# A change to a kernel

A Trainium2 kernel in Tile. Each change is traced through the code before it is run; then its result is given, and at the end why.

## The inputs

From the reference program:

~~~python
D_MODEL = 1024
BATCH = 1
SEQ = 512
DEPTH = 2
GRID_W = 64
CTX_LEN = 256
NORM_EPS = 1e-6
N_MOD = 6
MASK_VALUE = -1e30
POOL_WINDOWS = (2, 4, 8, 16)
N_POOL_GROUPS = len(POOL_WINDOWS)
POOL_GROUP_DIM = D_MODEL // 8
D_POOL = N_POOL_GROUPS * POOL_GROUP_DIM
HEAD_DIM = 64
N_Q_HEADS = D_MODEL // 128
N_KV_HEADS = N_Q_HEADS // 4
GQA_GROUP = N_Q_HEADS // N_KV_HEADS
D_ATTN = N_Q_HEADS * HEAD_DIM
D_KV = N_KV_HEADS * HEAD_DIM
WINDOW = 128
ATTN_BLOCK = 128
ROPE_THETA = 10000.0
ROPE_AXIS_DIM = HEAD_DIM // 2
ROPE_FREQS = ROPE_AXIS_DIM // 2
CHUNK = 128
N_SG_GROUPS = 4
D_SG = D_MODEL // 2
SG_GROUP_DIM = D_SG // N_SG_GROUPS
N_BRANCHES = 3
OFF_Q = D_POOL
OFF_K = OFF_Q + D_ATTN
OFF_V = OFF_K + D_KV
OFF_U = OFF_V + D_KV
OFF_SV = OFF_U + D_SG
OFF_GATE = OFF_SV + D_SG
D_IN = OFF_GATE + N_BRANCHES * D_MODEL
D_FF = -(-8 * D_MODEL // (3 * 256)) * 256
kernel_name = 'hybrid_pool_swa_gmlp_dit'
_drawn_inputs = setup_inputs
def setup_inputs(seed: int = 0) -> dict:
    key = jax.random.key(seed)
    ks = jax.random.split(key, 24)
    f32 = jnp.float32
    def nrm(k, shape, scale):
        return jax.random.normal(k, shape, f32) * scale
    def gain(k, shape):
        return 1.0 + 0.02 * jax.random.normal(k, shape, f32)
    return {
        'x': nrm(ks[0], (BATCH, SEQ, D_MODEL), 1.0),
        'c': nrm(ks[1], (BATCH, D_MODEL), 1.0),
        'ctx': nrm(ks[2], (BATCH, CTX_LEN, D_MODEL), 1.0),
        'c_ctx': nrm(ks[3], (D_MODEL,), 1.0),
        'w_mod': nrm(ks[4], (DEPTH, D_MODEL, N_MOD * D_MODEL), 0.5 * D_MODEL ** -0.5),
        'b_mod': nrm(ks[5], (DEPTH, N_MOD * D_MODEL), 0.02),
        'norm1_gain': gain(ks[6], (DEPTH, D_MODEL)),
        'norm2_gain': gain(ks[7], (DEPTH, D_MODEL)),
        'w_in': nrm(ks[8], (DEPTH, D_MODEL, D_IN), D_MODEL ** -0.5),
        'w_pool': nrm(ks[9], (DEPTH, N_POOL_GROUPS, POOL_GROUP_DIM, POOL_GROUP_DIM), POOL_GROUP_DIM ** -0.5),
        'pool_scale': gain(ks[10], (DEPTH, D_POOL)),
        'attn_sink': nrm(ks[11], (DEPTH, N_Q_HEADS), 0.5),
        'sg_v_gain': gain(ks[12], (DEPTH, D_SG)),
        'w_spatial': nrm(ks[13], (DEPTH, N_SG_GROUPS, CHUNK, CHUNK), CHUNK ** -0.5),
        'b_spatial': gain(ks[14], (DEPTH, N_SG_GROUPS, CHUNK)),
        'w_br_pool': nrm(ks[15], (DEPTH, D_POOL, D_MODEL), D_POOL ** -0.5),
        'w_br_attn': nrm(ks[16], (DEPTH, D_ATTN, D_MODEL), D_ATTN ** -0.5),
        'w_br_sg': nrm(ks[17], (DEPTH, D_SG, D_MODEL), D_SG ** -0.5),
        'w_out': nrm(ks[18], (DEPTH, D_MODEL, D_MODEL), D_MODEL ** -0.5),
        'w_ffn_in': nrm(ks[19], (DEPTH, D_MODEL, 2 * D_FF), D_MODEL ** -0.5),
        'w_ffn_out': nrm(ks[20], (DEPTH, D_FF, D_MODEL), D_FF ** -0.5),
        'final_gain': gain(ks[21], (D_MODEL,)),
    }
def setup_inputs(seed=0):
    import zlib
    import numpy as np
    out = dict(_drawn_inputs(seed))
    spreads = {}
    factors = {'ctx': 3.536,
     'norm1_gain': 7.299,
     'norm2_gain': 6.701,
     'pool_scale': 8.0,
     'attn_sink': 8.0,
     'sg_v_gain': 8.0,
     'b_spatial': 8.0,
     'final_gain': 2.746}
    for name, (base, spread) in spreads.items():
        noise = np.random.default_rng([zlib.crc32(name.encode()), seed]).standard_normal(out[name].shape)
        drawn = base * np.exp(spread * noise) if base else spread * noise
        out[name] = __import__('jax').numpy.asarray(drawn.astype(out[name].dtype))
    for name, factor in factors.items():
        out[name] = (out[name] * factor).astype(out[name].dtype)
    return out
~~~

## The kernel

This version passes the check below. Parts that the changes do not touch are left out, as marked.

~~~python
import math
from contextlib import ExitStack
import concourse.bass as bass
import concourse.tile as tile
from concourse import mybir
from concourse.masks import make_identity
from concourse._compat import with_exitstack
F32 = mybir.dt.float32
F32R = mybir.dt.float32r
BF16 = mybir.dt.bfloat16
AF = mybir.ActivationFunctionType
ALU = mybir.AluOpType
AX = mybir.AxisListType
P = 128
D = 1024
KT = D // P
SEQ = 512
CTX = 256
DEPTH = 2
EPS = 1e-6
GRID_W = 64
HD = 64
NQ = 8
OFF_Q, OFF_K, OFF_V, OFF_U, OFF_SV, OFF_GATE = 512, 1024, 1152, 1280, 1792, 2304
DFF = 2816
NF = DFF // P
FCH = 4
NEG = -1.0e30
class Stream:
    def __init__(self, name, t0, T, r):
        self.name, self.t0, self.T, self.r = name, t0, T, r
        self.NB = T // P
    @property
    def cols(self):
        return slice(self.t0, self.t0 + self.T)
@with_exitstack
def hybrid_dit_kernel(ctx, tc, I, out):
# ... lines 38 to 53 stand in the diff
    NT = CTX + SEQ
# ... lines 55 to 61 stand in the diff
    identb = cst.tile([P, P], BF16, name="identb")
    V.tensor_copy(identb, ident)
    ones = cst.tile([P, P], F32, name="ones")
    V.memset(ones, 1.0)
    half_neg = cst.tile([P, 8], F32, name="half_neg")
    V.memset(half_neg, -0.5)
    maskp = cst.tile([P, P], BF16, name="maskp")
    maskn = cst.tile([P, P], BF16, name="maskn")
    for m, sgn in ((maskp, 1), (maskn, -1)):
        G.memset(m, 0.0)
        G.affine_select(out=m, in_=m, compare_op=ALU.is_ge, fill=NEG, base=0,
                        pattern=[[sgn, P]], channel_multiplier=-sgn)
    cosT = cst.tile([P, SEQ], F32, name="cosT")
    sinT = cst.tile([P, SEQ], F32, name="sinT")
    edge = cst.tile([P, 4, 2, 8], F32, name="edge")
    rowsA = cst.tile([64, P], F32, name="rowsA")
    rowsB = cst.tile([96, P], F32, name="rowsB")
    R_C, R_CC, R_N1, R_N2, R_PS, R_SG = 0, 8, 16, 32, 48, 56
    for r0, src in ((R_C, I["c"].rearrange("b (a p) -> (b a) p", p=P)),
                    (R_CC, I["c_ctx"].rearrange("(a p) -> a p", p=P)),
                    (R_N1, I["norm1_gain"].rearrange("l (a p) -> (l a) p", p=P)),
                    (R_N2, I["norm2_gain"].rearrange("l (a p) -> (l a) p", p=P)),
                    (R_PS, I["pool_scale"].rearrange("l (a p) -> (l a) p", p=P)),
                    (R_SG, I["sg_v_gain"].rearrange("l (a p) -> (l a) p", p=P))):
        n = src.shape[0]
        nc.scalar.dma_start(rowsA[r0:r0 + n, :], src)
    nc.scalar.dma_start(rowsB, I["b_mod"].rearrange("l (a p) -> (l a) p", p=P))
    X = cst.tile([P, KT, NT], F32, name="X")
    ssx = cst.tile([P, NT // P], F32, name="ssx")
    xin = {}
    for s in (SC, SX):
        src = I["ctx"] if s is SC else I["x"]
        for b2 in range(s.T // 256):
            xt = act.tile([P, 2, D], F32, tag="S8", name=f"xin_{s.name}{b2}")
            nc.scalar.dma_start(xt, src[0, b2 * 256:(b2 + 1) * 256, :].rearrange("(b p) d -> p b d", p=P))
            for b in range(2):
                xin[s.t0 // P + b2 * 2 + b] = xt[:, b, :]
    colsA = cst.tile([P, 64], F32, name="colsA")
    colsB = cst.tile([P, 96], F32, name="colsB")
    for rows, cols, n in ((rowsA, colsA, 64), (rowsB, colsB, 96)):
        ps = pmain("ps_rows")
        T_.transpose(ps[:, :n], rows, ident[:n, :n])
        V.tensor_copy(cols, ps[:, :n])
    scv = cst.tile([P, KT, 32], F32, name="scv")
    V.memset(scv, 0.0)
    for r in range(2):
        S.activation(scv[:, :, r], colsA[:, r * 8:r * 8 + 8], AF.Silu)
    sink_b = cst.tile([P, DEPTH * NQ], F32, name="sink_b")
    nsink_b = cst.tile([P, DEPTH * NQ], F32, name="nsink_b")
    for b in range(NT // P):
        junk = act.tile([P, D], F32, tag="S8", name=f"junk{b}")
        S.activation(junk, xin[b], AF.Square, accum_out=ssx[:, b:b + 1])
        for k4 in range(2):
            ps = pmain(f"ps_xt{b}_{k4}")
            for k in range(4):
                T_.transpose(ps[:, k * P:(k + 1) * P], xin[b][:, (k4 * 4 + k) * P:(k4 * 4 + k + 1) * P], ident)
            V.tensor_copy(X[:, k4 * 4:k4 * 4 + 4, b * P:(b + 1) * P], ps.rearrange("p (k t) -> p k t", k=4))
    modv, A1, A2 = {}, {}, {}
    for l in range(DEPTH):
# ... lines 121 to 128 stand in the diff
            mv = raw.rearrange("p (t j c) -> p j t c", j=4, c=32)
# ... lines 130 to 135 stand in the diff
                        mT.rearrange("p (t c) -> p t c", c=32)[:, :, 0:2],
                        colsB[:, l * 48 + q * 16:l * 48 + (q + 1) * 16].unsqueeze(2).to_broadcast([P, 16, 2]),
                        ALU.add)
        if q == 0 or q == 2:
            dst, o, rg = (A1[l], 8, R_N1) if q == 0 else (A2[l], 32, R_N2)
# ... lines 141 to 146 stand in the diff
        S.activation(wh, raw_ap, AF.Copy)
        V.tensor_tensor(wl, raw_ap, wh.bitcast(F32), ALU.subtract)
        return wh, wl
    def units(src, kt, nm):
        n = src.shape[1]
        per = 2048 // kt
        un = 1024 // kt
        for c0 in range(0, n, per):
            w = min(per, n - c0)
            raw = rawp.tile([P, kt, w], F32, tag="raw", name=f"raw_{nm}_{c0}")
            nc.sync.dma_start(raw, src[:, c0:c0 + w].rearrange("(k p) n -> p k n", p=P))
            for u0 in range(0, w, un):
                uw = min(un, w - u0)
                wh, wl = split_unit(raw[:, :, u0:u0 + uw], kt, uw, f"{nm}_{c0}_{u0}")
# ... lines 161 to 173 stand in the diff
                m = min(per, n - a)
                t = act.tile([P, m, T], F32R, tag="S8", name=f"{nm}{x}{a}")
                lst += [t[:, i, :] for i in range(m)]
        return H, L
    def split_act(H, L, src):
        S.activation(H, src, AF.Copy)
        V.tensor_tensor(L, src, H.bitcast(F32), ALU.subtract)
    def act_tile(n, T, nm, dt=F32):
        return act.tile([P, n, T], dt, tag="S8", name=nm)
    def rstd(ss_ap, nb, nm, div):
        v = sml.tile([P, 8], F32, tag="rv", name=f"v_{nm}")[:, :nb]
        V.tensor_scalar(v, ss_ap, 1.0 / div, EPS, ALU.mult, ALU.add)
        rs = sml.tile([P, 8], F32, tag="rs", name=f"rs_{nm}")[:, :nb]
        G.tensor_tensor(rs, v, half_neg[:, :nb], ALU.pow)
        return rs
    def rstd_cols(s, ss, nm):
        rs = rstd(ss, s.NB, nm, D)
        dg = t2(f"dg_{nm}", s.T)
        V.tensor_tensor(dg.rearrange("p (b t) -> p b t", t=P),
                        ident.unsqueeze(1).to_broadcast([P, s.NB, P]),
                        rs.unsqueeze(2).to_broadcast([P, s.NB, P]), ALU.mult)
        ps = pmain(f"ps_rb_{nm}")
        T_.matmul(ps[:, :s.T], ones, dg, start=True, stop=True)
        rb = t2(f"rb_{nm}", s.T)
        V.tensor_copy(rb, ps[:, :s.T])
        return rb
# ... lines 200 to 206 stand in the diff
        H, L = pair_tiles(KT, s.T, nm)
        for k in range(KT):
            t = t2(f"t_{nm}{k}", s.T)
            V.tensor_tensor(t, X[:, k, s.cols], rb, ALU.mult)
# ... lines 211 to 224 stand in the diff
        sw = t2(f"sw_{nm}")
        V.stream_shuffle(sw, ps, shuf)
        G.tensor_tensor(sw, sw, sinT, ALU.mult)
        V.tensor_tensor(dst, ps, cosT, ALU.mult)
        V.tensor_tensor(dst, dst, sw, ALU.add)
# ... lines 230 to 236 stand in the diff
        else:
            S.activation(k, ps, AF.Copy)
        kh = t2(f"kh{l}{s.name}", s.T, F32R)
# ... lines 240 to 259 stand in the diff
            q = t2(f"q{nm}", s.T)
            if rot:
                rope(ps, q, f"q{nm}")
            else:
                S.activation(q, ps, AF.Copy)
# ... lines 265 to 423 stand in the diff
                pg = pmain(f"pg{nm0}{br}{n}")[:, :s.T]
# ... lines 425 to 430 stand in the diff
                    V.scalar_tensor_tensor(yacc[n], tg, 1.0, pb, ALU.add, ALU.mult)
                else:
                    V.scalar_tensor_tensor(tg, tg, 1.0, pb, ALU.add, ALU.mult)
                    if bi == 1:
                        G.tensor_tensor(yacc[n], yacc[n], tg, ALU.add)
                    else:
                        if n % per == 0:
                            for x in range(2):
                                t = act.tile([P, per, s.T], F32R, tag="S8", name=f"yo{nm0}{n}{x}")
                                yo[x].extend(t[:, i, :] for i in range(per))
# ... lines 441 to 513 stand in the diff
    ssf = cst.tile([P, 4, KT], F32, name="ssf")
    def last_tile(s, n):
        ps = pmain(f"ps_yt{n}")
        for b in range(4):
            T_.transpose(ps[:, b * P:(b + 1) * P], X[:, n, CTX + b * P:CTX + (b + 1) * P], ident)
        for b in range(4):
            junk = t2(f"jf{n}{b}", P)
            S.activation(junk, ps[:, b * P:(b + 1) * P], AF.Square, accum_out=ssf[:, b, n:n + 1])
# ... lines 522 to 528 stand in the diff
    for b in range(4):
        y = yt[b // 2][:, b % 2, :]
        if b % 2:
            S.activation(y, y, AF.Copy, scale=rs[:, b:b + 1])
        else:
            V.tensor_scalar(y, y, rs[:, b:b + 1], None, ALU.mult)
        (nc.sync if b % 2 else nc.scalar).dma_start(out[0, b * P:(b + 1) * P, :], y)
_INS = ["x", "c", "ctx", "c_ctx", "w_mod", "b_mod", "norm1_gain", "norm2_gain", "w_in", "w_pool", "pool_scale",
        "attn_sink", "sg_v_gain", "w_spatial", "b_spatial", "w_br_pool", "w_br_attn", "w_br_sg", "w_out",
        "w_ffn_in", "w_ffn_out", "final_gain"]
def _shape_constants():
    import numpy as np
    nf = HD // 4
    inv = np.float32(10000.0) ** (-np.arange(nf, dtype=np.float32) / np.float32(nf))
    t = np.arange(SEQ)
    ang = {0: (t // GRID_W).astype(np.float32)[:, None] * inv[None, :],
           1: (t % GRID_W).astype(np.float32)[:, None] * inv[None, :]}
    cos = np.zeros((P, SEQ), np.float32)
    sin = np.zeros((P, SEQ), np.float32)
    for p in range(P):
        a = ang[(p // 32) % 2][:, p % 16]
        cos[p] = np.cos(a)
        sin[p] = np.sin(a) * (-1.0 if p % 32 < 16 else 1.0)
    edge = np.ones((4, 2, 8), np.float32)
    for g in range(4):
        h = 1 << g
        for j in range(8):
            edge[g, 0, j] = 2 * h / min(2 * h, j + h)
            edge[g, 1, j] = 2 * h / min(2 * h, 8 - j + h)
    return {"cos": cos, "sin": sin, "edge": np.ascontiguousarray(np.broadcast_to(edge.reshape(1, 64), (P, 64)))}
# ... lines 559 to 574 left out
~~~

## The check

Each version is built for the chip and then run in the instruction-level simulator with its race detector on. The run must end, and the outputs must be finite and agree with the reference within bounds. A version can fail by a data race, a semaphore race, a deadlock, NaN or inf, wrong values, a read of memory that it has not written, or a refusal by the build. The simulator fills memory that was never written with NaN and refuses most reads of bytes that still belong to an earlier tile. Tile gives a tile its slot at its first write; tiles of one tag take their slots in the order in which the code first writes them, while other ready work may be reordered; a deadlock over slots is found when the kernel is built.

## Change 1, to the kernel above

~~~diff
--- before.py
+++ after.py
@@ -38,16 +38,14 @@
     nc = tc.nc
     V, S, G, T_ = nc.vector, nc.scalar, nc.gpsimd, nc.tensor
     cst = ctx.enter_context(tc.tile_pool(name="cst", bufs=1))
-    lay = ctx.enter_context(tc.tile_pool(name="lay", bufs=1))
     rawp = ctx.enter_context(tc.tile_pool(name="rawp", bufs=2))
     hlp = ctx.enter_context(tc.tile_pool(name="hlp", bufs=3))
     act = ctx.enter_context(tc.tile_pool(name="act", bufs=11))
-    tmp = ctx.enter_context(tc.tile_pool(name="tmp", bufs=6))
+    tmp = ctx.enter_context(tc.tile_pool(name="tmp", bufs=8))
     att = ctx.enter_context(tc.tile_pool(name="att", bufs=2))
     sml = ctx.enter_context(tc.tile_pool(name="sml", bufs=4))
     ps_m = ctx.enter_context(tc.tile_pool(name="ps_m", bufs=3, space=bass.MemoryType.PSUM))
-    ps_s = ctx.enter_context(tc.tile_pool(name="ps_s", bufs=1, space=bass.MemoryType.PSUM))
-    ps_t = ctx.enter_context(tc.tile_pool(name="ps_t", bufs=1, space=bass.MemoryType.PSUM))
+    ps_s = ctx.enter_context(tc.tile_pool(name="ps_s", bufs=2, space=bass.MemoryType.PSUM))
     ps_y = ctx.enter_context(tc.tile_pool(name="ps_y", bufs=1, space=bass.MemoryType.PSUM))
     SC = Stream("c", 0, CTX, 1)
     SX = Stream("x", CTX, SEQ, 0)
@@ -55,7 +53,7 @@
     def pmain(nm):
         return ps_m.tile([P, 512], F32, tag="pm", name=nm)
     def t2(nm, n=512, dt=F32):
-        t = tmp.tile([P, 512], dt, tag="t2", name=nm)
+        t = tmp.tile([P, 528], dt, tag="t2", name=nm)
         return t[:, :n]
     ident = cst.tile([P, P], F32, name="ident")
     make_identity(nc, ident)
@@ -121,8 +119,8 @@
         modv[l] = cst.tile([P, 48, 2], F32, name=f"modv{l}")
         A1[l] = cst.tile([P, KT, 2], F32, name=f"A1_{l}")
         A2[l] = cst.tile([P, KT, 2], F32, name=f"A2_{l}")
-    def emit_mod(l, q):
-        ps = pmain(f"ps_mod{l}{q}")
+    def mod_steps(l, q):
+        ps = ps_y.tile([P, 512], F32, tag="py", name=f"ps_mod{l}{q}")
         for k in range(KT):
             raw = rawp.tile([P, 2048], F32, tag="raw", name=f"wm{l}{q}{k}")
             nc.sync.dma_start(raw, I["w_mod"][l, k * P:(k + 1) * P, q * 2048:(q + 1) * 2048])
@@ -130,6 +128,7 @@
             for j in range(4):
                 T_.matmul(ps[32 * j:32 * j + 32, :].rearrange("p (t c) -> p t c", c=32),
                           scv[:, k, :], mv[:, j], start=(k == 0), stop=(k == KT - 1))
+            yield
         mT = t2(f"mT{l}{q}")
         V.transpose(mT, ps)
         V.tensor_tensor(modv[l][:, q * 16:(q + 1) * 16, :],
@@ -141,6 +140,19 @@
             V.scalar_tensor_tensor(dst, modv[l][:, o:o + 8, :], 1.0,
                                    colsA[:, rg + l * 8:rg + l * 8 + 8].unsqueeze(2).to_broadcast([P, 8, 2]),
                                    ALU.add, ALU.mult)
+    class Filler:
+        def __init__(self):
+            self.gens = []
+        def add(self, gen):
+            self.gens.append(gen)
+        def tick(self):
+            for g in list(self.gens):
+                if next(g, self) is self:
+                    self.gens.remove(g)
+        def drain(self):
+            while self.gens:
+                self.tick()
+    fill = Filler()
     def split_unit(raw_ap, kt, n, nm):
         wh = hlp.tile([P, kt, n], F32R, tag="WH", name=f"wh_{nm}")
         wl = hlp.tile([P, kt, n], F32R, tag="WL", name=f"wl_{nm}")
@@ -161,13 +173,18 @@
                 for j in range(0, uw, P):
                     yield wh[:, :, j:j + P], wl[:, :, j:j + P]
     def gemm(ps, w, kt, H, L):
-        wh, wl = w
+        gemms([(ps, w)], kt, H, L)
+    def gemms(pw, kt, H, L):
         for k in range(kt):
-            T_.matmul(ps, wh[:, k, :], H[k], start=(k == 0), stop=False)
-            T_.matmul(ps, wh[:, k, :], L[k], start=False, stop=False)
-            T_.matmul(ps, wl[:, k, :], H[k], start=False, stop=(k == kt - 1))
+            for ps, (wh, wl) in pw:
+                T_.matmul(ps, wh[:, k, :], H[k], start=(k == 0), stop=False)
+                T_.matmul(ps, wh[:, k, :], L[k], start=False, stop=False)
+                T_.matmul(ps, wl[:, k, :], H[k], start=False, stop=(k == kt - 1))
     def pair_tiles(n, T, nm):
         per = 2048 // T
+        if 2 * n <= per:
+            t = act.tile([P, 2, n, T], F32R, tag="S8", name=f"{nm}hl")
+            return [t[:, 0, i, :] for i in range(n)], [t[:, 1, i, :] for i in range(n)]
         H, L = [], []
         for lst, x in ((H, "h"), (L, "l")):
             for a in range(0, n, per):
@@ -200,7 +217,8 @@
     def token_ss(s, acc, nm):
         ps = pmain(f"ps_ss_{nm}")
         for b in range(s.NB):
-            T_.matmul(ps[:, b:b + 1], acc[:, b * P:(b + 1) * P], ones[:, 0:1], start=True, stop=True)
+            for i, a in enumerate(acc):
+                T_.matmul(ps[:, b:b + 1], a[:, b * P:(b + 1) * P], ones[:, 0:1], start=(i == 0), stop=(i == len(acc) - 1))
         return ps[:, :s.NB]
     def modulated(s, ss, A, Sh, nm):
         rb = rstd_cols(s, ss, nm)
@@ -211,14 +229,14 @@
             V.tensor_scalar(t, t, A[:, k, s.r:s.r + 1], Sh[:, k, s.r:s.r + 1], ALU.mult, ALU.add)
             split_act(H[k], L[k], t)
         return H, L
-    def add_square(s, k, acc, nm):
-        if k == 0:
-            S.activation(acc, X[:, k, s.cols], AF.Square)
+    def add_square(s, n, acc, nm):
+        q = t2(f"sq_{nm}{n}", s.T)
+        S.activation(q, X[:, n, s.cols], AF.Square)
+        if n == 0 or n == KT - 1:
+            acc.append(q)
         else:
-            q = t2(f"sq_{nm}{k}", s.T)
-            S.activation(q, X[:, k, s.cols], AF.Square)
-            G.tensor_tensor(acc, acc, q, ALU.add)
-    KHL = [cst.tile([P, NT], F32R, name=f"KHL{g}") for g in range(2)]
+            G.tensor_tensor(acc[0], acc[0], q, ALU.add)
+    KK = [cst.tile([P, 2, NT], F32R, name=f"KK{g}") for g in range(2)]
     vtm = cst.tile([P, NT // P, P], F32, name="vtm")
     shuf = [(i + 16) % 32 for i in range(32)]
     def rope(ps, dst, nm):
@@ -230,7 +248,8 @@
     def keys_values(s, l, H, L, rot):
         us = units(I["w_in"][l][:, OFF_K:OFF_U], KT, f"kv{l}{s.name}")
         ps = pmain(f"ps_k{l}{s.name}")[:, :s.T]
-        gemm(ps, next(us), KT, H, L)
+        psv = pmain(f"ps_v{l}{s.name}")[:, :s.T]
+        gemms([(ps, next(us)), (psv, next(us))], KT, H, L)
         k = t2(f"k{l}{s.name}", s.T)
         if rot:
             rope(ps, k, f"k{l}")
@@ -240,20 +259,19 @@
         kl = t2(f"kl{l}{s.name}", s.T, F32R)
         split_act(kh, kl, k)
         for g in range(2):
-            nc.gpsimd.dma_start(KHL[g][0:HD, s.cols], kh[g * HD:(g + 1) * HD, :])
-            nc.gpsimd.dma_start(KHL[g][HD:P, s.cols], kl[g * HD:(g + 1) * HD, :])
-        ps = pmain(f"ps_v{l}{s.name}")[:, :s.T]
-        gemm(ps, next(us), KT, H, L)
+            for d in range(2):
+                for x, src in enumerate((kh, kl)):
+                    nc.gpsimd.dma_start(KK[g][d * HD:(d + 1) * HD, x, s.cols], src[g * HD:(g + 1) * HD, :])
         v = t2(f"v{l}{s.name}", s.T)
-        S.activation(v, ps, AF.Copy)
+        S.activation(v, psv, AF.Copy)
         ps = pmain(f"ps_vt{l}{s.name}")[:, :s.T]
         for b in range(s.NB):
             T_.transpose(ps[:, b * P:(b + 1) * P], v[:, b * P:(b + 1) * P], ident)
         b0 = s.t0 // P
         V.tensor_copy(vtm[:, b0:b0 + s.NB, :], ps.rearrange("p (b d) -> p b d", d=P))
-    def attention(s, l, H, L, rot, YH, YL):
-        us = units(I["w_in"][l][:, OFF_Q:OFF_K], KT, f"q{l}{s.name}")
-        for t in range(4):
+    def queries(s, l, H, L, rot, us, ts):
+        Q = act.tile([P, len(ts), 2, s.T], F32R, tag="S8", name=f"Q{l}{s.name}{ts[0]}")
+        for t in ts:
             nm = f"{l}{s.name}{t}"
             ps = pmain(f"ps_q{nm}")[:, :s.T]
             gemm(ps, next(us), KT, H, L)
@@ -265,159 +283,225 @@
             qh = t2(f"qh{nm}", s.T, F32R)
             ql = t2(f"ql{nm}", s.T, F32R)
             split_act(qh, ql, q)
-            QD = act.tile([P, 2, 2, s.T], F32R, tag="S8", name=f"QD{nm}")
             for i in range(2):
-                for d in range(2):
-                    for x, src in enumerate((qh, ql)):
-                        nc.gpsimd.dma_start(QD[d * HD:(d + 1) * HD, i, x, :], src[i * HD:(i + 1) * HD, :])
-            for b in range(s.NB):
-                py = ps_y.tile([P, 512], F32, tag="py", name=f"py{nm}{b}")
-                for i in range(2):
-                    attn_unit(s, l, 2 * t + i, b, QD[:, i], py[i * HD:(i + 1) * HD, :P], f"{nm}{b}{i}")
-                split_act(YH[t][:, b * P:(b + 1) * P], YL[t][:, b * P:(b + 1) * P], py[:, :P])
-    def attn_unit(s, l, h, b, QD, py, nm):
-        g = h // 4
+                for x, src in enumerate((qh, ql)):
+                    nc.gpsimd.dma_start(Q[x * HD:(x + 1) * HD, t - ts[0], i, :], src[i * HD:(i + 1) * HD, :])
+            yield Q[:, t - ts[0]]
+    def attention(s, l, H, L, rot, YH, YL):
+        us = units(I["w_in"][l][:, OFF_Q:OFF_K], KT, f"q{l}{s.name}")
+        QT = []
+        per = 1024 // s.T
+        first = queries(s, l, H, L, rot, us, list(range(per)))
+        for q in first:
+            QT.append(q)
+            yield
+        work = [(t, b) for t in range(4) for b in range(s.NB)]
+        pys, st1, st2 = {}, None, None
+        pend = None
+        for w in work + [None, None]:
+            if w is not None and w[0] == len(QT):
+                pend = queries(s, l, H, L, rot, us, list(range(per, 4)))
+            while pend is not None:
+                q = next(pend, None)
+                if q is None:
+                    pend = None
+                else:
+                    QT.append(q)
+                    if st2 is not None:
+                        weigh(s, l, st2, pys, YH, YL)
+                    st2 = None if st1 is None else turn(s, st1)
+                    st1 = None
+                    yield
+            if st2 is not None:
+                weigh(s, l, st2, pys, YH, YL)
+            st2 = None if st1 is None else turn(s, st1)
+            st1 = None if w is None else score(s, l, w, QT[w[0]])
+            yield
+    def key_blocks(s, b):
         kb0 = CTX // P
         if s.r == 0:
             lo, hi = max(0, b - 1), min(s.NB - 1, b + 1)
-            blocks = list(range(kb0 + lo, kb0 + hi + 1)) + list(range(kb0))
-            nl = (hi - lo + 1) * P
-        else:
-            lo = hi = 0
-            nl = 0
-            blocks = list(range(kb0))
+            return list(range(kb0 + lo, kb0 + hi + 1)) + list(range(kb0)), lo, hi
+        return list(range(kb0)), 0, -1
+    def score(s, l, w, Q):
+        t, b = w
+        g = t // 2
+        blocks, lo, hi = key_blocks(s, b)
         nk = len(blocks) * P
+        nl = (hi - lo + 1) * P
         st = 512 - nl
-        ps = ps_s.tile([P, 1024], F32, tag="ps", name=f"s{nm}")
-        for x in range(2):
-            lh = QD[:, x, b * P:(b + 1) * P]
-            if nl:
-                T_.matmul(ps[:, st:512], lh, KHL[g][:, CTX + lo * P:CTX + (hi + 1) * P], start=(x == 0), stop=(x == 1))
-                if x == 0:
-                    if lo < b:
-                        T_.matmul(ps[:, st:st + P], identb, maskp, start=False, stop=False)
-                    if hi > b:
-                        T_.matmul(ps[:, 512 - P:512], identb, maskn, start=False, stop=False)
-            T_.matmul(ps[:, 512:512 + CTX], lh, KHL[g][:, 0:CTX], start=(x == 0), stop=(x == 1))
-        sc = ps[:, st:st + nk]
-        sm = sml.tile([P, 8], F32, tag="sm", name=f"sm{nm}")
-        V.tensor_reduce(sm[:, 0:1], sc, AX.X, ALU.max)
-        j = l * NQ + h
-        V.tensor_scalar(sm[:, 1:2], sm[:, 0:1], -(HD ** -0.5), nsink_b[:, j:j + 1], ALU.mult, ALU.min)
-        pr = att.tile([P, 640], F32, tag="pr", name=f"pr{nm}")[:, :nk]
-        S.activation(pr, sc, AF.Exp, bias=sm[:, 1:2], scale=HD ** -0.5, accum_out=sm[:, 2:3])
-        S.activation(sm[:, 3:4], sm[:, 1:2], AF.Exp, bias=sink_b[:, j:j + 1])
-        V.tensor_tensor(sm[:, 4:5], sm[:, 2:3], sm[:, 3:4], ALU.add)
-        V.reciprocal(sm[:, 5:6], sm[:, 4:5])
-        V.tensor_scalar(pr, pr, sm[:, 5:6], None, ALU.mult)
-        pt = ps_t.tile([P, 1024], F32, tag="pt", name=f"pt{nm}")
-        for a in range(len(blocks)):
-            T_.transpose(pt[:, a * P:(a + 1) * P], pr[:, a * P:(a + 1) * P], ident)
-        pT = att.tile([P, 640], F32, tag="pT", name=f"pT{nm}")
-        S.activation(pT[:, :nk], pt[:, :nk], AF.Copy)
+        out = []
+        for i in range(2):
+            nm = f"{l}{s.name}{t}{b}{i}"
+            ps = ps_s.tile([P, 1024], F32, tag="ps", name=f"s{nm}")
+            lh = Q[:, i, b * P:(b + 1) * P]
+            for x in range(2):
+                if nl:
+                    T_.matmul(ps[:, st:512], lh, KK[g][:, x, CTX + lo * P:CTX + (hi + 1) * P], start=(x == 0), stop=(x == 1))
+                    if x == 0:
+                        if lo < b:
+                            T_.matmul(ps[:, st:st + P], identb, maskp, start=False, stop=False)
+                        if hi > b:
+                            T_.matmul(ps[:, 512 - P:512], identb, maskn, start=False, stop=False)
+                T_.matmul(ps[:, 512:512 + CTX], lh, KK[g][:, x, 0:CTX], start=(x == 0), stop=(x == 1))
+            sc = ps[:, st:st + nk]
+            sm = sml.tile([P, 8], F32, tag="sm", name=f"sm{nm}")
+            V.tensor_reduce(sm[:, 0:1], sc, AX.X, ALU.max)
+            j = l * NQ + 2 * t + i
+            V.tensor_scalar(sm[:, 1:2], sm[:, 0:1], -(HD ** -0.5), nsink_b[:, j:j + 1], ALU.mult, ALU.min)
+            pr = att.tile([P, 640], F32, tag="pr", name=f"pr{nm}")[:, :nk]
+            S.activation(pr, sc, AF.Exp, bias=sm[:, 1:2], scale=HD ** -0.5, accum_out=sm[:, 2:3])
+            S.activation(sm[:, 3:4], sm[:, 1:2], AF.Exp, bias=sink_b[:, j:j + 1])
+            V.tensor_tensor(sm[:, 4:5], sm[:, 2:3], sm[:, 3:4], ALU.add)
+            V.reciprocal(sm[:, 5:6], sm[:, 4:5])
+            V.tensor_scalar(pr, pr, sm[:, 5:6], None, ALU.mult)
+            out.append(pr)
+        return w, blocks, out, f"{l}{s.name}{t}{b}"
+    def turn(s, st):
+        w, blocks, prs, nm = st
+        n = len(blocks)
+        pTs = []
+        for i in range(2):
+            pT = att.tile([P, 640], F32, tag="pT", name=f"pT{nm}{i}")
+            for a0 in range(0, n, 4):
+                m = min(4, n - a0)
+                pt = pmain(f"pt{nm}{i}{a0}")
+                for a in range(m):
+                    T_.transpose(pt[:, a * P:(a + 1) * P], prs[i][:, (a0 + a) * P:(a0 + a + 1) * P], ident)
+                if i:
+                    S.activation(pT[:, a0 * P:(a0 + m) * P], pt[:, :m * P], AF.Copy)
+                else:
+                    V.tensor_copy(pT[:, a0 * P:(a0 + m) * P], pt[:, :m * P])
+            pTs.append(pT)
+        return w, blocks, pTs, nm
+    def weigh(s, l, st, pys, YH, YL):
+        (t, b), blocks, pTs, nm = st
+        g = t // 2
+        if b == 0:
+            pys[t] = ps_y.tile([P, 512], F32, tag="py", name=f"py{nm}")
+        py = pys[t]
         for a, kb in enumerate(blocks):
-            T_.matmul(py, vtm[:, kb, g * HD:(g + 1) * HD], pT[:, a * P:(a + 1) * P],
-                      start=(a == 0), stop=(a == len(blocks) - 1))
+            for i in range(2):
+                T_.matmul(py[i * HD:(i + 1) * HD, b * P:(b + 1) * P], vtm[:, kb, g * HD:(g + 1) * HD],
+                          pTs[i][:, a * P:(a + 1) * P], start=(a == 0), stop=(a == len(blocks) - 1))
+        if b == s.NB - 1:
+            split_act(YH[t], YL[t], py[:, :s.T])
     def spatial(s, l, H, L, YH, YL):
         nm0 = f"{l}{s.name}"
-        gu = act_tile(4, s.T, f"gu{nm0}")
-        us = units(I["w_in"][l][:, OFF_U:OFF_SV], KT, f"u{nm0}")
-        for g in range(4):
-            ps = pmain(f"ps_u{nm0}{g}")[:, :s.T]
-            gemm(ps, next(us), KT, H, L)
-            S.activation(gu[:, g, :], ps, AF.Gelu_apprx_tanh)
         gv = act_tile(4, s.T, f"gv{nm0}")
         us = units(I["w_in"][l][:, OFF_SV:OFF_GATE], KT, f"sv{nm0}")
         for g in range(4):
             ps = pmain(f"ps_sv{nm0}{g}")[:, :s.T]
             gemm(ps, next(us), KT, H, L)
             S.activation(gv[:, g, :], ps, AF.Gelu_apprx_tanh)
+        wraw = t2(f"wsr{nm0}").rearrange("p (g r) -> p g r", g=4)
+        nc.gpsimd.dma_start(wraw, I["w_spatial"][l].rearrange("g p r -> p g r"))
+        bsp = t2(f"bsp{nm0}").rearrange("p (g r) -> p g r", g=4)
+        nc.gpsimd.dma_start(bsp, I["b_spatial"][l].rearrange("g p -> (g p)").unsqueeze(0).to_broadcast([P, 512]).rearrange("q (g p) -> q g p", g=4))
+        gu = act_tile(4, s.T, f"gu{nm0}")
         vn = act_tile(s.NB, 512, f"vn{nm0}")
+        wsp = t2(f"wsp{nm0}").rearrange("p (g r) -> p g r", g=4)
         ss = sml.tile([P, 8], F32, tag="rv", name=f"ssv{nm0}")
-        for b in range(s.NB):
-            ps = pmain(f"ps_svt{nm0}{b}")
-            for g in range(4):
-                T_.transpose(ps[:, g * P:(g + 1) * P], gv[:, g, b * P:(b + 1) * P], ident)
-            junk = t2(f"jk{nm0}{b}")
-            S.activation(junk, ps, AF.Square, accum_out=ss[:, b:b + 1])
-            V.tensor_copy(vn[:, b, :], ps)
+        us = units(I["w_in"][l][:, OFF_U:OFF_SV], KT, f"u{nm0}")
+        for g in range(4):
+            ps = pmain(f"ps_u{nm0}{g}")[:, :s.T]
+            gemm(ps, next(us), KT, H, L)
+            S.activation(gu[:, g, :], ps, AF.Gelu_apprx_tanh)
+            if g < s.NB:
+                ps = pmain(f"ps_svt{nm0}{g}")
+                for a in range(4):
+                    T_.transpose(ps[:, a * P:(a + 1) * P], gv[:, a, g * P:(g + 1) * P], ident)
+                junk = t2(f"jk{nm0}{g}")
+                S.activation(junk, ps, AF.Square, accum_out=ss[:, g:g + 1])
+                V.tensor_copy(vn[:, g, :], ps)
+            if g == 0:
+                ps = pmain(f"ps_wsp{nm0}")
+                for a in range(4):
+                    T_.transpose(ps[:, a * P:(a + 1) * P], wraw[:, a, :], ident)
+                V.tensor_copy(wsp, ps.rearrange("p (g r) -> p g r", g=4))
         rs = rstd(ss[:, :s.NB], s.NB, f"sv{nm0}", 512)
         for b in range(s.NB):
             V.tensor_scalar(vn[:, b, :], vn[:, b, :], rs[:, b:b + 1], None, ALU.mult)
+        yield
         for g in range(4):
             ps = pmain(f"ps_sp{nm0}{g}")[:, :s.T]
             for b in range(s.NB):
-                T_.matmul(ps[:, b * P:(b + 1) * P], vn[:, b, g * P:(g + 1) * P], wspT[l][:, g, :], start=True, stop=True)
+                T_.matmul(ps[:, b * P:(b + 1) * P], vn[:, b, g * P:(g + 1) * P], wsp[:, g, :], start=True, stop=True)
             m = t2(f"mx{nm0}{g}", s.T)
             V.scalar_tensor_tensor(m.rearrange("p (b t) -> p b t", t=P), ps.rearrange("p (b t) -> p b t", t=P),
                                    colsA[:, R_SG + l * 4 + g:R_SG + l * 4 + g + 1],
-                                   bsp[l][:, g, :].unsqueeze(1).to_broadcast([P, s.NB, P]), ALU.mult, ALU.add)
+                                   bsp[:, g, :].unsqueeze(1).to_broadcast([P, s.NB, P]), ALU.mult, ALU.add)
             V.tensor_tensor(m, m, gu[:, g, :], ALU.mult)
             split_act(YH[g], YL[g], m)
+        yield
     def pooling(s, l, H, L, YH, YL):
         nm0 = f"{l}{s.name}"
         W = s.T + 16
-        a = act.tile([P, 4, W], F32, tag="S8", name=f"a{nm0}")
-        G.memset(a[:, :, 0:8], 0.0)
-        G.memset(a[:, :, 8 + s.T:], 0.0)
         us = units(I["w_in"][l][:, 0:OFF_Q], KT, f"a{nm0}")
-        for g in range(4):
-            ps = pmain(f"ps_a{nm0}{g}")[:, :s.T]
-            gemm(ps, next(us), KT, H, L)
-            S.activation(a[:, g, 8:8 + s.T], ps, AF.Copy)
-        wsum = act.tile([P, 4, W], F32, tag="S8", name=f"ws{nm0}")
-        src = a
-        for lv in range(4):
-            n = W - (2 << lv) + 1
-            d = 1 << lv
-            G.tensor_tensor(wsum[:, lv:, :n], src[:, lv:, :n], src[:, lv:, d:d + n], ALU.add)
-            src = wsum
-        for g in range(4):
-            hw = 1 << g
-            o = 8 - hw
-            w = wsum[:, g, o:o + s.T]
-            V.tensor_tensor(w[:, 0:8], w[:, 0:8], edge[:, g, 0, :], ALU.mult)
-            V.tensor_tensor(w[:, s.T - 8:], w[:, s.T - 8:], edge[:, g, 1, :], ALU.mult)
-            pl = t2(f"pl{nm0}{g}", s.T)
-            V.scalar_tensor_tensor(pl, w, 1.0 / (2 * hw), a[:, g, 8:8 + s.T], ALU.mult, ALU.subtract)
+        wp = t2(f"wp{nm0}").rearrange("p (g r) -> p g r", g=4)
+        nc.gpsimd.dma_start(wp, I["w_pool"][l].rearrange("g c d -> c g d"))
+        def mix(g, pl):
             ps = pmain(f"ps_pl{nm0}{g}")[:, :s.T]
-            T_.matmul(ps, wpool[l][:, g, :], pl, start=True, stop=True)
+            T_.matmul(ps, wp[:, g, :], pl, start=True, stop=True)
             sc = colsA[:, R_PS + l * 4 + g:R_PS + l * 4 + g + 1]
             S.activation(YH[g], ps, AF.Copy, scale=sc)
             V.scalar_tensor_tensor(YL[g], ps, sc, YH[g].bitcast(F32), ALU.mult, ALU.subtract)
-    def layer_consts(l):
-        wspT[l] = lay.tile([P, 4, P], F32, tag="wsp", name=f"wspT{l}")
-        wpool[l] = lay.tile([P, 4, P], F32, tag="wpool", name=f"wpool{l}")
-        bsp[l] = lay.tile([P, 4, P], F32, tag="bsp", name=f"bsp{l}")
-        w = t2(f"wsp{l}").rearrange("p (g r) -> p g r", g=4)
-        nc.gpsimd.dma_start(w, I["w_spatial"][l].rearrange("g p r -> p g r"))
-        ps = pmain(f"ps_wsp{l}")
+        pend = None
         for g in range(4):
-            T_.transpose(ps[:, g * P:(g + 1) * P], w[:, g, :], ident)
-        V.tensor_copy(wspT[l], ps.rearrange("p (g r) -> p g r", g=4))
-        nc.gpsimd.dma_start(wpool[l], I["w_pool"][l].rearrange("g c d -> c g d"))
-        nc.gpsimd.dma_start(bsp[l], I["b_spatial"][l].rearrange("g p -> (g p)").unsqueeze(0).to_broadcast([P, 512]).rearrange("q (g p) -> q g p", g=4))
-    wspT, wpool, bsp = {}, {}, {}
-    def mixer(s, l, H, L, between=()):
-        between = list(between)
+            a = t2(f"a{nm0}{g}", W)
+            G.memset(a[:, 0:8], 0.0)
+            G.memset(a[:, 8 + s.T:], 0.0)
+            ps = pmain(f"ps_a{nm0}{g}")[:, :s.T]
+            gemm(ps, next(us), KT, H, L)
+            S.activation(a[:, 8:8 + s.T], ps, AF.Copy)
+            w = t2(f"ws{nm0}{g}", W)
+            src = a
+            for lv in range(g + 1):
+                d = 1 << lv
+                n = W - 2 * d + 1
+                G.tensor_tensor(w[:, :n], src[:, :n], src[:, d:d + n], ALU.add)
+                src = w
+            hw = 1 << g
+            w = w[:, 8 - hw:8 - hw + s.T]
+            V.tensor_tensor(w[:, 0:8], w[:, 0:8], edge[:, g, 0, :], ALU.mult)
+            V.tensor_tensor(w[:, s.T - 8:], w[:, s.T - 8:], edge[:, g, 1, :], ALU.mult)
+            V.scalar_tensor_tensor(w, w, 1.0 / (2 * hw), a[:, 8:8 + s.T], ALU.mult, ALU.subtract)
+            if pend is not None:
+                mix(*pend)
+            pend = (g, w)
+            yield
+        yield
+        mix(*pend)
+    def mixer(s, l, H, L, mods=(), then=None):
         nm0 = f"{l}{s.name}"
         rot = s.r == 0
         per = 2048 // s.T
+        keys_values(s, l, H, L, rot)
+        Y = {2: pair_tiles(4, s.T, f"y2{nm0}")}
+        sp = spatial(s, l, H, L, *Y[2])
+        next(sp)
+        Y[1] = pair_tiles(4, s.T, f"y1{nm0}")
+        at = attention(s, l, H, L, rot, *Y[1])
+        for _ in range(per // 2):
+            next(at)
+        next(sp)
+        fill.add(at)
         yo = ([], [])
         yacc = []
         for a in range(0, KT, per):
             t = act.tile([P, per, s.T], F32, tag="S8", name=f"yacc{nm0}{a}")
             yacc += [t[:, i, :] for i in range(per)]
         names = {0: "w_br_pool", 1: "w_br_attn", 2: "w_br_sg"}
-        for bi, br in enumerate((2, 0, 1)):
-            yH, yL = pair_tiles(4, s.T, f"y{br}{nm0}")
-            if br == 2:
-                spatial(s, l, H, L, yH, yL)
-            elif br == 0:
-                pooling(s, l, H, L, yH, yL)
-            else:
-                keys_values(s, l, H, L, rot)
-                attention(s, l, H, L, rot, yH, yL)
+        for bi, br in enumerate((2, 1, 0)):
+            if br == 1:
+                fill.drain()
+                Y[0] = pair_tiles(4, s.T, f"y0{nm0}")
+                fill.add(pooling(s, l, H, L, *Y[0]))
+            if br < 2 and br < len(mods):
+                fill.add(mod_steps(*mods[1 - br] if len(mods) == 2 else mods[0]))
+            if br == 0 and then is not None:
+                then()
+            yH, yL = Y[br]
             gs = units(I["w_in"][l][:, OFF_GATE + br * D:OFF_GATE + (br + 1) * D], KT, f"g{nm0}{br}")
             bs = units(I[names[br]][l], 4, f"b{nm0}{br}")
             for n in range(KT):
@@ -425,6 +509,7 @@
                 gemm(pg, next(gs), KT, H, L)
                 tg = t2(f"tg{nm0}{br}{n}", s.T)
                 S.activation(tg, pg, AF.Tanh, scale=0.5)
+                fill.tick()
                 pb = pmain(f"pb{nm0}{br}{n}")[:, :s.T]
                 gemm(pb, next(bs), 4, yH, yL)
                 if bi == 0:
@@ -441,73 +526,100 @@
                         G.tensor_tensor(tg, yacc[n], tg, ALU.add)
                         S.activation(yo[0][n], tg, AF.Copy, scale=0.5)
                         V.scalar_tensor_tensor(yo[1][n], tg, 0.5, yo[0][n].bitcast(F32), ALU.mult, ALU.subtract)
-            if between:
-                between.pop(0)()
+                fill.tick()
+            if br == 1:
+                fill.drain()
+        fill.drain()
         us = units(I["w_out"][l], KT, f"wo{nm0}")
-        acc = sml.tile([P, 512], F32, tag=f"acc{s.name}", bufs=1, name=f"acc{nm0}")[:, :s.T]
+        acc = []
         for n in range(KT):
             ps = pmain(f"po{nm0}{n}")[:, :s.T]
             gemm(ps, next(us), KT, *yo)
             V.scalar_tensor_tensor(X[:, n, s.cols], ps, modv[l][:, 16 + n, s.r:s.r + 1], X[:, n, s.cols], ALU.mult, ALU.add)
             add_square(s, n, acc, f"m{nm0}")
         return acc
-    def ffn(streams, l, hs, last, on_tile):
-        j0 = 0
+    def ffn(streams, l, hs, on_tile, mods=()):
         fi, fo = I["w_ffn_in"][l], I["w_ffn_out"][l]
-        while j0 < NF:
-            m = min(FCH, NF - j0)
-            fin = j0 + m == NF
-            A = {s.name: pair_tiles(m, s.T, f"f{l}{s.name}{j0}") for s in streams}
-            gu = units(fi[:, j0 * P:(j0 + m) * P], KT, f"fg{l}{j0}")
-            uu = units(fi[:, DFF + j0 * P:DFF + (j0 + m) * P], KT, f"fu{l}{j0}")
-            for j in range(m):
-                wg, wu = next(gu), next(uu)
-                sg = {}
-                for s in streams:
-                    ps = pmain(f"pfg{l}{s.name}{j0}{j}")[:, :s.T]
-                    gemm(ps, wg, KT, *hs[s.name])
-                    sg[s.name] = t2(f"sg{l}{s.name}{j0}{j}", s.T)
-                    S.activation(sg[s.name], ps, AF.Silu)
-                for s in streams:
-                    ps = pmain(f"pfu{l}{s.name}{j0}{j}")[:, :s.T]
-                    gemm(ps, wu, KT, *hs[s.name])
-                    t = sg[s.name]
-                    V.tensor_tensor(t, t, ps, ALU.mult)
-                    split_act(A[s.name][0][j], A[s.name][1][j], t)
-            ou = units(fo[j0 * P:(j0 + m) * P, :], m, f"fo{l}{j0}") if 2048 % m == 0 and m in (1, 2, 4, 8) else None
-            for n in range(KT):
-                w = next(ou)
-                for s in streams:
-                    ps = pmain(f"pfo{l}{s.name}{j0}{n}")[:, :s.T]
-                    gemm(ps, w, m, *A[s.name])
-                    V.scalar_tensor_tensor(X[:, n, s.cols], ps, modv[l][:, 40 + n, s.r:s.r + 1], X[:, n, s.cols],
-                                           ALU.mult, ALU.add)
-                    if fin:
-                        on_tile(s, n)
-            j0 += m
-    emit_mod(0, 0)
+        TT = sum(s.T for s in streams)
+        two = 2 * 2 * TT <= 2048
+        A, hold = [], []
+        for m in mods:
+            fill.add(m)
+        def chunk(c0):
+            m = min(FCH, NF - c0)
+            fin = c0 + m == NF
+            ou = units(fo[c0 * P:(c0 + m) * P, :], m, f"fo{l}{c0}")
+            def one(s, n, w):
+                ps = pmain(f"pfo{l}{s.name}{c0}{n}")[:, :s.T]
+                gemm(ps, w, m, [A[c0 + j][s.name][0] for j in range(m)], [A[c0 + j][s.name][1] for j in range(m)])
+                V.scalar_tensor_tensor(X[:, n, s.cols], ps, modv[l][:, 40 + n, s.r:s.r + 1], X[:, n, s.cols],
+                                       ALU.mult, ALU.add)
+                if fin:
+                    on_tile(s, n)
+            if fin:
+                ws = [next(ou) for _ in range(KT)]
+                for s in reversed(streams):
+                    for n in range(KT):
+                        one(s, n, ws[n])
+            else:
+                for n in range(KT):
+                    w = next(ou)
+                    for s in streams:
+                        one(s, n, w)
+                    if n % 2:
+                        fill.tick()
+        gu = uu = None
+        for j in range(NF):
+            if j % FCH == 0:
+                w = min(FCH, NF - j) * P
+                gu = units(fi[:, j * P:j * P + w], KT, f"fg{l}{j}")
+                uu = units(fi[:, DFF + j * P:DFF + j * P + w], KT, f"fu{l}{j}")
+            if j % 2 == 0 or not two:
+                hold = act.tile([P, 2 if two else 1, 2, TT], F32R, tag="S8", name=f"fa{l}{j}")
+            o, a = 0, {}
+            for s in streams:
+                a[s.name] = [hold[:, j % 2 if two else 0, x, o:o + s.T] for x in range(2)]
+                o += s.T
+            A.append(a)
+            wg, wu = next(gu), next(uu)
+            for s in streams:
+                psg = pmain(f"pfg{l}{s.name}{j}")[:, :s.T]
+                psu = pmain(f"pfu{l}{s.name}{j}")[:, :s.T]
+                if j == 0:
+                    gemms([(psg, wg), (psu, wu)], KT, *hs[s.name])
+                else:
+                    gemm(psg, wg, KT, *hs[s.name])
+                t = t2(f"sg{l}{s.name}{j}", s.T)
+                S.activation(t, psg, AF.Silu)
+                if j:
+                    gemm(psu, wu, KT, *hs[s.name])
+                V.tensor_tensor(t, t, psu, ALU.mult)
+                split_act(*a[s.name], t)
+            if j % FCH == 0 and j:
+                chunk(j - FCH)
+        chunk(NF - (NF % FCH or FCH))
+    fill.add(mod_steps(0, 0))
+    fill.drain()
     nc.gpsimd.dma_start(sink_b, I["attn_sink"].rearrange("l h -> (l h)").unsqueeze(0).to_broadcast([P, DEPTH * NQ]))
     V.tensor_scalar(nsink_b, sink_b, -1.0, None, ALU.mult)
     nc.gpsimd.dma_start(cosT, I["cos"])
     nc.gpsimd.dma_start(sinT, I["sin"])
     nc.gpsimd.dma_start(edge, I["edge"].rearrange("p (g e j) -> p g e j", g=4, e=2))
-    layer_consts(0)
-    hc = modulated(SC, ssx[:, 0:2], A1[0], modv[0][:, 0:8, :], "n1c0")
-    accc = mixer(SC, 0, *hc, between=[lambda: emit_mod(0, 1)])
-    hx = modulated(SX, ssx[:, 2:6], A1[0], modv[0][:, 0:8, :], "n1x0")
-    hc2 = None
-    accx = mixer(SX, 0, *hx, between=[lambda: emit_mod(0, 2)])
-    hc2 = modulated(SC, token_ss(SC, accc, "n2c0"), A2[0], modv[0][:, 24:32, :], "n2c0")
-    hx2 = modulated(SX, token_ss(SX, accx, "n2x0"), A2[0], modv[0][:, 24:32, :], "n2x0")
-    emit_mod(1, 0)
-    layer_consts(1)
-    accs = {s.name: sml.tile([P, 512], F32, tag=f"acc{s.name}", bufs=1, name=f"accf{s.name}")[:, :s.T] for s in (SC, SX)}
-    ffn([SC, SX], 0, {"c": hc2, "x": hx2}, False, lambda s, n: add_square(s, n, accs[s.name], f"f0{s.name}"))
-    hc = modulated(SC, token_ss(SC, accs["c"], "n1c1"), A1[1], modv[1][:, 0:8, :], "n1c1")
-    keys_values(SC, 1, *hc, False)
-    hx = modulated(SX, token_ss(SX, accs["x"], "n1x1"), A1[1], modv[1][:, 0:8, :], "n1x1")
-    accx = mixer(SX, 1, *hx, between=[lambda: emit_mod(1, 1), lambda: emit_mod(1, 2)])
-    hx2 = modulated(SX, token_ss(SX, accx, "n2x1"), A2[1], modv[1][:, 24:32, :], "n2x1")
+    hs = {}
+    def enter(s, l, key, ss, A, Sh):
+        hs[key] = modulated(s, ss, A[l], modv[l][:, Sh:Sh + 8, :], f"{key}{l}")
+    enter(SC, 0, "c", ssx[:, 0:2], A1, 0)
+    accc = mixer(SC, 0, *hs["c"], mods=[(0, 1)], then=lambda: enter(SX, 0, "x", ssx[:, 2:6], A1, 0))
+    accx = mixer(SX, 0, *hs["x"], mods=[(0, 2)])
+    enter(SC, 0, "c", token_ss(SC, accc, "n2c0"), A2, 24)
+    enter(SX, 0, "x", token_ss(SX, accx, "n2x0"), A2, 24)
+    accs = {"c": [], "x": []}
+    ffn([SC, SX], 0, hs, lambda s, n: add_square(s, n, accs[s.name], f"f0{s.name}"), mods=[mod_steps(1, 0)])
+    enter(SX, 1, "x", token_ss(SX, accs["x"], "n1x1"), A1, 0)
+    enter(SC, 1, "c", token_ss(SC, accs["c"], "n1c1"), A1, 0)
+    keys_values(SC, 1, *hs["c"], False)
+    accx = mixer(SX, 1, *hs["x"], mods=[(1, 1), (1, 2)])
+    enter(SX, 1, "x", token_ss(SX, accx, "n2x1"), A2, 24)
     yt = [act.tile([P, 2, D], F32, tag="S8", name=f"yt{i}") for i in range(2)]
     fg = act.tile([P, D], F32, tag="S8", name="fg")
     nc.gpsimd.dma_start(fg, I["final_gain"].unsqueeze(0).to_broadcast([P, D]))
@@ -522,7 +634,7 @@
         for b2 in range(2):
             V.tensor_tensor(yt[b2][:, :, n * P:(n + 1) * P], ps[:, b2 * 256:(b2 + 1) * 256].rearrange("p (b t) -> p b t", t=P),
                             fg[:, n * P:(n + 1) * P].unsqueeze(1).to_broadcast([P, 2, P]), ALU.mult)
-    ffn([SX], 1, {"x": hx2}, True, last_tile)
+    ffn([SX], 1, hs, last_tile)
     sst = sml.tile([P, 8], F32, tag="rv", name="sst")[:, :4]
     V.tensor_reduce(sst, ssf, AX.X, ALU.add)
     rs = rstd(sst, 4, "fin", D)
~~~

### Trace

1. The diff, hunk by hunk.
   - Pools: `lay` and `ps_t` go. `tmp` goes from 6 to 8 bufs and `ps_s` from 1 to 2. `rawp` stays at `bufs=2`, `hlp` at 3, `act` at 11.
   - `t2` tiles widen to 528 columns.
   - `emit_mod` becomes the generator `mod_steps`, on PSUM tag `py`.
   - `Filler` is new; it steps generators inside other loops.
   - `gemms` interleaves several outputs over k. `pair_tiles` may pack H and L into one S8 tile.
   - `token_ss` and `add_square` take a list of two accumulators.
   - `KHL` becomes `KK`, with key halves duplicated over partitions. Q tiles hold high and low halves over partitions.
   - Attention is split into `score`, `turn` and `weigh` over `ps`, `pm` and `py`.
   - `spatial` and `pooling` become generators that load their own weights into `t2` tiles.
   - `mixer` runs branches 2, 1, 0 with `fill.tick()` twice per n.
   - `ffn` delays each output chunk but the last to after the next j, and ticks inside those chunks.
   - The main sequence is reordered through `enter`.

2. PSUM banks: does the new set fit? `ps_m` takes 3 banks. `ps_s` takes two tiles of 1024 fp32, 4096 bytes each, so 4 banks. `ps_y` takes 1. The total is 8, which is exactly the 8 banks of 2 KiB per partition in the Trainium skill's PSUM page.

3. SBUF growth: `KK` adds 6144 bytes and `lay` removes 6144. `tmp` goes from 6×2048 to 8×2112, adding 4608. The largest S8 tile falls from 4·528·4 = 8448 to 8192, saving 11·256 = 2816. The `acc` tiles disappear from `sml`. There is no growth in sum.

4. `Filler.tick`: does `next(g, self) is self` misfire? The generators yield None or, inside `queries`, tiles consumed by `attention`. Only exhaustion returns `self`, and a list copy is iterated. It behaves.

5. `Q` and `KK` algebra: Q holds `qh` on partitions 0–63 and `ql` on 64–127. `KK[g][:, x]` repeats kh (x=0) or kl (x=1) on both halves. The two matmuls give (qh+ql)·kh and (qh+ql)·kl, so the product is complete. `g = t // 2` matches `h // 4` for h = 2t+i.

6. Slots of S8 in the x mixer: H and L take 4, Y[2] 2, yacc 2, Y[1] 2 and one Q, in total 11. Does the second Q overlap the first? After the two query steps, the eighth tick scores (1,3), the last reader of Q0. The ninth writes the second Q, so Q0 is already finished with. In the last branch, yo's second pair comes at n=4, when yacc's first tile was last read at n=3: 4+1+2+4 = 11. It fits.

7. PSUM tag `py`: can `mod_steps` and attention both hold the single slot? For stream c only `(0, 1)` is added, at br 0. For layer 1 the first is added at br 1, after `fill.drain()` has finished attention. They never overlap.

8. Tag `raw`, two slots. `units` writes a raw tile by DMA and then splits it lazily: `for u0 in range(0, w, un)` calls `split_unit` only when the generator is advanced. With kt=8, per is 256 and un is 128, so a raw tile serves two `next` calls and stays live between them. With kt=4, per is 512 and un is 256; a raw tile serves four calls, with splits at calls 1 and 3.

9. In branch 2 of stream c, which generators are open? All four c queries ran in the `per // 2` = 4 steps before the loop, so attention ticks load no weights. Only `gs` and `bs` hold raw tiles, two in all. This branch gets by.

10. Branch 1 of stream c, trip n=0. `fill.add(pooling(...))` has been executed.
    - `gemm(pg, next(gs), ...)` writes raw g0 (columns 0–255) and splits its first 128. Its second half is split at n=1.
    - `fill.tick()` starts `pooling`. At g=0, `gemm(ps, next(us), ...)` writes raw a0, columns 0–255 of `w_in`, and splits the first 128. Its second half is split at the next tick.
    - `gemm(pb, next(bs), 4, ...)` must now write raw b0.

    Both slots are held: g0 has a reader at n=1, and a0 has one at the tick that ends n=0. Both come after raw b0 in the code.

11. Can the scheduler run those later splits first? The split of a0's second half writes a new `WH` tile and a new `WL` tile. The code order of the first writes of tag `WH` is g0, a0, b0, then a0's second half, then g0's second half. Tiles of one tag are first written in that order, so the `WH` for a0's second half comes after the one for b0. That one is filled from raw b0, which is waiting for a slot. The cycle is: raw b0 waits for the release of a0 or g0, the release waits for a later split, that split's `WH` waits behind b0's `WH`, and b0's `WH` waits for raw b0. The three `hlp` bufs do not alter the order, and nothing on the printed lines splits the remaining halves early.

12. Does the old code show that three are tolerated? There branch work ended before the gate loop, so only `gs` and `bs` were open. The old `ffn` finished `gu` and `uu` before `ou`. Two slots sufficed, so that code gives no such evidence.

13. The `ffn` repeats the pattern. At j=4, `next(gu)` and `next(uu)` leave two half-used raw tiles. Then `chunk(0)` asks for `ou`'s raw tile before j=5 splits the rest. A third live tile again meets two slots.

14. Modulation data: `(0, 1)` is drained before w_out reads `modv` 16+n, and `(0, 2)` before `A2`. `mod_steps(1, 0)` needs nine steps and would have 20 ticks in the five non-final chunks. Order of values is sound.

15. Weighing: the S8 and `py` counts close, and the arithmetic of keys and queries is consistent. The raw-slot cycle in the first mixer, stream c, branch 1, n=0, does not depend on timing, and it recurs in `ffn`. Since a slot cycle is found at build time, it would come before any run-time fault. The forecast is a deadlock over the two `raw` slots.

Verdict before the run: it deadlocks (chance of passing: 6 in 100).

### Result

The version deadlocked.

~~~text
DeadlockException: Deadlock detected!
Tile raw_b0c1_0_1685 (needed by I-1686, InstDMACopy from kernel.py::169) is waiting for a slot of tag 'raw' of pool 'rawp' (bufs=2); all of that tag's slots are held by raw_a0c_0_1648, raw_g0c1_0_1610.
If the tiles on a line above must be live at the same time, raise bufs= for their tag or give some of them another tag.
  line 683, in kernel: with tile.TileContext(nc) as tc:
~~~

## Trying a fix

Steps 10 and 11 found this: the message's raw_b0c1_0 waits while raw_a0c_0 and raw_g0c1_0 hold both slots. Step 13's ffn case shares the cause. A repair must let each raw tile finish within the next() that loads it; setting per equal to un does so everywhere.

~~~diff
--- before.py
+++ after.py
@@ -162,5 +162,5 @@
     def units(src, kt, nm):
         n = src.shape[1]
-        per = 2048 // kt
+        per = 1024 // kt
         un = 1024 // kt
         for c0 in range(0, n, per):
~~~

Each raw tile is now split whole when loaded, so no open generator keeps one, in the mixer or ffn. WH and WL keep their order, with at most three live for three slots. SBUF does not grow; a third 8192-byte raw slot would exceed the roughly 4 KiB left. A recount gives at most 11 S8 tiles, with accc held at most 7 t2 tiles of 8. A second, hidden fault such as a race or wrong value is the remaining risk. Chance of passing: 82 in 100.

The patched version passed the check.

The pass confirms that the one-line change ends the slot cycle; the patched version was not run on a chip. The patch cures the fault in the mixer and in `ffn` alike and keeps all the interleaving. It gives up the wide `units` loads: each now fills at most half of an 8192-byte `raw` slot, and a tile's second half is no longer fetched ahead. No further place needs mending. The try's "must" is too strong: it is enough that no more than one raw tile is still to be read where the next is first written, or that the reads left over can run before that write.

## Why change 1 failed

The deciding rule is the check's: tiles of one tag are first written in code order. A split that would release a raw tile also first-writes later `WH` and `WL` tiles, so it cannot pass the split whose raw tile still waits for a slot.

Before the change, branch work ended before the gate loop, and `gu` and `uu` were used up before `ou` opened, so no third half-read raw tile was wanted.

On a chip. The build stops while the instructions are being ordered, so no program exists and nothing reaches a chip.

On a chip. The build stops while the instructions are being ordered, so no program exists and nothing reaches a chip.

The trace in hindsight. The forecast was right, with the true cause. Steps 10 and 11 decided it, and they hold.

Step 6's "4+1+2+4 = 11" holds for the last branch of the x mixer: at n=4 the live S8 tiles are H and L 4, yacc's second tile 1, Y[0] 2 and yo's two pairs 4. No `then` is passed to that mixer, so nothing is left out of the count.

The failing build named only the mixer's cycle, not step 13's second site in `ffn`. The patched version builds with both sites mended by the same line, and its pass agrees with the S8 and `py` counts of steps 6 and 7.

To carry over. When a change interleaves generators that load and lazily split tiles of one tag, count the tiles each suspended generator still has to read, and compare with `bufs` at the next first write of that tag. If they fill all the slots, it is a deadlock when none of the reads that would free a slot can run before that write, as here through the order of `WH` and `WL`.
